# A change to a kernel

A Trainium2 kernel in raw Bass. Each change is traced through the code before it is run; then its result is given, and at the end why.

## The inputs

From the reference program:

~~~python
D_MODEL = 1024
BATCH = 1
SEQ = 128
DEPTH = 2
DEC_BATCH = 1
DEC_SEQ = 256
PAST_LEN = 128
GRID_W = 64
N_BRANCH = 4
BRANCH_W = D_MODEL // 4
HEAD_DIM = 64
Q_BLOCK = 128
NA_HEADS = BRANCH_W // HEAD_DIM
NA_WIN_R = 8
NA_WIN_C = 16
SWA_HEADS = BRANCH_W // HEAD_DIM
SWA_KV_HEADS = SWA_HEADS // 2
SWA_WINDOW = 128
SWA_BLOCK = 128
HY_WIDTH = BRANCH_W
HY_ORDER = 2
HY_FREQS = 16
HY_EMB = 1 + 2 * HY_FREQS
HY_HIDDEN = 64
HY_MIN_DECAY = 3.07
HY_MAX_DECAY = 15.35
DIFF_HD = 32
DIFF_HEADS = BRANCH_W // (2 * DIFF_HD)
D_FF = 128 * ((8 * D_MODEL // 3 + 127) // 128)
ROPE_BASE = 10000.0
EPS = 1e-6
NEG = -1e30
N_MOD = 9
NA_W = 3 * NA_HEADS * HEAD_DIM
SWA_QW = SWA_HEADS * HEAD_DIM
SWA_KVW = SWA_KV_HEADS * HEAD_DIM
SWA_W = SWA_QW + 2 * SWA_KVW
HY_IN_W = 3 * HY_WIDTH
DIFF_W = 3 * DIFF_HEADS * 2 * DIFF_HD
GATE_W = N_BRANCH * D_MODEL
SPLIT_IDX = (NA_W, NA_W + SWA_W, NA_W + SWA_W + HY_IN_W, NA_W + SWA_W + HY_IN_W + DIFF_W)
IN_W = SPLIT_IDX[-1] + GATE_W
~~~

The reference program's inputs, by name, type and shape:

~~~text
x_prompt: float32 [1, 128, 1024]
x_sample: float32 [1, 256, 1024]
cache_na_k: float32 [1, 2, 4, 128, 64]
cache_na_v: float32 [1, 2, 4, 128, 64]
cache_swa_k: float32 [1, 2, 2, 128, 64]
cache_swa_v: float32 [1, 2, 2, 128, 64]
cache_diff_k: float32 [1, 2, 4, 128, 64]
cache_diff_v: float32 [1, 2, 4, 128, 64]
c: float32 [1, 1024]
c_ctx: float32 [1024]
w_ada: float32 [2, 1024, 9216]
b_ada: float32 [2, 9216]
norm_ffn1: float32 [2, 1024]
norm_mix: float32 [2, 1024]
norm_ffn2: float32 [2, 1024]
final_norm: float32 [1024]
ffn1_w1: float32 [2, 1024, 2816]
ffn1_w3: float32 [2, 1024, 2816]
ffn1_w2: float32 [2, 2816, 1024]
ffn2_w1: float32 [2, 1024, 2816]
ffn2_w3: float32 [2, 1024, 2816]
ffn2_w2: float32 [2, 2816, 1024]
w_in: float32 [2, 1024, 6912]
w_branch: float32 [2, 4, 256, 1024]
w_out: float32 [2, 1024, 1024]
na_rpb: float32 [2, 4, 15, 31]
swa_sink: float32 [2, 4]
hy_short_w: float32 [2, 3, 768]
hy_short_b: float32 [2, 768]
hy_w1: float32 [2, 33, 64]
hy_b1: float32 [2, 64]
hy_w2: float32 [2, 64, 64]
hy_b2: float32 [2, 64]
hy_w3: float32 [2, 64, 1024]
hy_sin_freq: float32 [2, 64]
hy_log_decay: float32 [2, 1024]
hy_skip: float32 [2, 2, 256]
diff_lambda: float32 [2, 4, 32]
diff_subln: float32 [2, 64]
~~~

## The kernel

This version passes the check below. Parts that the changes do not touch are left out, as marked.

~~~python
import math
from contextlib import ExitStack
import numpy as np
import concourse.bass as bass
from concourse import mybir
F32 = mybir.dt.float32
F32R = mybir.dt.float32r
ALU = mybir.AluOpType
ACT = mybir.ActivationFunctionType
AX_X = mybir.AxisListType.X
D, T_CTX, T_DEN, DEPTH, PAST = 1024, 128, 256, 2, 128
GRID_W, WIN_R, WIN_C = 64, 8, 16
D_FF = 2816
P = 128
T = T_CTX + T_DEN
# ... lines 16 to 22 left out
GROUPS = ((0, T_CTX), (T_CTX, T))
# ... lines 24 to 46 left out
K_TM = K_NTN + 3
# ... lines 48 to 53 left out
V_FIN = V_NORM + DEPTH * 3 * C
V_SHORT = V_FIN + C
V_SKIP = V_SHORT + DEPTH * 24
# ... lines 57 to 66 left out
    def __init__(self, kind, n0, tiles, l=0, which=0, hp=0, ffn=0, q=0, third=0, iters=0, first=False):
        self.kind, self.n0, self.tiles, self.l, self.which, self.hp = kind, n0, tiles, l, which, hp
        self.ffn, self.q, self.third, self.iters, self.first = ffn, q, third, iters, first
def phases():
    out, n = [], 0
    def add(kind, tiles=0, **more):
# ... lines 73 to 75 left out
    def feed_forward(l, ffn):
        for third, fbs in enumerate(THIRDS):
            add("up", 2 * fbs, l=l, ffn=ffn, q=2 * l + ffn, third=third, iters=fbs // 2, first=third == 0)
            add("down", C, l=l, ffn=ffn, q=2 * l + ffn, third=third)
    for l in range(DEPTH):
        add("norm", l=l, which=0)
        feed_forward(l, 0)
        add("norm", l=l, which=1, hp=2 * l + 1)
        add("mix", N_PROJ + 5 * C, l=l)
        add("norm", l=l, which=2)
        feed_forward(l, 1)
    add("norm", l=DEPTH - 1, which=3)
# ... lines 88 to 114 left out
    for n0 in MIX_N0:
# ... lines 116 to 134 left out
def attention_steps(*kinds):
# ... lines 136 to 141 left out
    for kind, w in units:
# ... lines 143 to 164 left out
        else:
            out += [2.6, ("probs", kind, w)]
            if kind == SWA:
                out.append(("short", w))
# ... lines 169 to 211 left out
def mix_plan():
# ... lines 213 to 236 left out
    plan += paced(parts(proj[FILTER_TILES:16]), [("vk", 0), 0.8, ("vk", 1), 0.2, ("rope", 0), ("rope", 1)] + na[:cut]) + paced(parts(proj[16:]), rest)
    gates = [[("fused", i, n) for n in range(C)] for i in range(4)]
    both = attention_steps(SWA, DF)
    gate_parts = parts(gates[0] + gates[1] + gates[2])
    until = len(parts(gates[0] + gates[1])) + 1
    plan += paced(gate_parts[:until], both)
    hy = [("fold", 0), ("fold", 1), 0.4]
    for o in range(2):
        hy += [("ytok", o, 0), 1.0, ("ytok", o, 1), 1.3, ("spectrum", o, 0), ("spectrum", o, 1), 1.4, ("spectrum", o, 2), 2.6,
               ("conv", o, 0), ("conv", o, 1), (2.8, 2.0)[o]]
    hy += [("hyout", 0), ("hyout", 1), 0.5]
    plan += paced(gate_parts[until:], hy)
    plan += parts(gates[3])
    out = [parts([("out", c)]) for c in range(C)]
    plan += out[0][:PARTS - 1] + out[1][:1] + out[0][PARTS - 1:] + out[1][1:] + [("xsquare", 0)]
    for c in range(2, C):
        plan += out[c] + [("xsquare", c - 1)]
    return staged(plan)
def build(nc, w_main, w_fused, w_ada, c_rep, consts, vecs, lam, x_in, rope, bias, logdecay, kctx, vctx, mlp_w, mlp_w3, zt, dft,
          y_out, nk, nv):
    ctx = ExitStack()
    with ctx:
        def sb(name, shape, dt=F32):
            return ctx.enter_context(nc.sbuf_tensor(name, shape, dt))
        def sem(name):
            return ctx.enter_context(nc.semaphore(name))
        x = sb("x", [P, C, T])
        h_hi, h_lo = sb("h_hi", [P, C, H_PITCH], F32R), sb("h_lo", [P, C, H_PITCH], F32R)
        raw = sb("raw", [P, RING, 1280])
        hi, lo = sb("hi", [P, RING, 1280], F32R), sb("lo", [P, RING, 1280], F32R)
        kk = sb("kk", [P, K_COLS])
        vv = sb("vv", [P, V_COLS])
        mod = sb("mod", [P, N_MOD * C, 2])
        coef = sb("coef", [P, 3, C, 2])
        modb = sb("modb", [P, 2, C, 2])
        kt = sb("kt", [P, 5, 512])
        q_swa = sb("q_swa", [P, 2, T])
        vt = sb("vt", [P, 4, 640])
        areaM, areaE, areaF = sb("areaM", [P, 3072]), sb("areaE", [P, 3072]), sb("areaF", [P, 3072])
        pr = sb("pr", [P, 2, T])
        prT = sb("prT", [P, T + 2])
        diag = prT[:, 0:T].rearrange("p (b t) -> p b t", b=TB)
        rstd_row, rstd_one = prT[:, 0:T], prT[:, 0:T + 2]
        with nc.sbuf_tensor("o_hi", [P, 2, 2, T], F32R) as o_hi, nc.sbuf_tensor("o_lo", [P, 2, 2, T], F32R) as o_lo:
# ... lines 281 to 286 stand in the diff
        areaG = sb("areaG", [P, 2 * C * T])
        hy = areaG[:, 0:7 * T].rearrange("p (j t) -> p j t", t=T)
        q_df = areaG[:, 7 * T:9 * T].rearrange("p (j t) -> p j t", t=T)
        q_na = areaG[:, 9 * T:11 * T].rearrange("p (j t) -> p j t", t=T)
        v_all = areaG[:, 11 * T:16 * T].rearrange("p (j t) -> p j t", t=T)
        k_tok = areaG[:, 11 * T:11 * T + 640].rearrange("p (j t) -> p j t", t=P)
        ths = (q_na, q_na, q_na, areaE[:, 0:2 * T].rearrange("p (j t) -> p j t", t=T))
        late = areaG[:, 11 * T:11 * T + 1024]
        gateds = (None, v_all[:, 3:5, :], v_all[:, 3:5, :], areaE[:, 2 * T:4 * T].rearrange("p (j t) -> p j t", t=T))
        h_f = areaM[:, :].rearrange("p (c t) -> p c t", t=T)
        merged = h_f
        taps = areaM[:, 0:1536].rearrange("p (k s c) -> p k s c", k=TB, s=2)
        dft_t = areaM[:, 1536:1536 + 1280]
        swapped = areaM[:, 0:7 * T_DEN].rearrange("p (j t) -> p j t", t=T_DEN)
        na_bias = areaE[:, 0:2048].rearrange("p (b h k) -> p b h k", b=2, h=4)
        rope_t = areaE[:, 2048:3072].rearrange("p (j t) -> p j t", t=T_DEN)
        y_tok = areaE[:, 0:768].rearrange("p (k c) -> p k c", k=TB)
        spec = areaE[:, 768:2304].rearrange("p (f s c) -> p f s c", f=TB, s=2)
        spec_t = areaE[:, 2304:2816].rearrange("p (s c) -> p s c", s=2)
        sub_n, sub_o = areaE[:, 2304:2304 + T], areaE[:, 2304 + T:2304 + 2 * T]
        sq = areaF[:, :].rearrange("p (c t) -> p c t", t=T)
        sil = areaF[:, 0:2 * (T + 2)].rearrange("p (s t) -> p s t", t=T + 2)
        gf = areaF[:, 2 * (T + 2):4 * (T + 2)].rearrange("p (s t) -> p s t", t=T + 2)
        filt = areaF[:, :].rearrange("p (o f s c) -> p o f s c", o=2, f=TB, s=2)
        fw3 = areaF[:, 1536:2560]
        fg = areaF[:, 2560:2560 + T]
        rate = areaG[:, 0:1024]
        win = areaG[:, 1024:1536]
        hab = areaG[:, 1536:2048]
        z_t = areaG[0:HY_EMB, 2048:2048 + T]
        fw1 = areaG[0:HY_EMB, 2432:2496]
        fw2 = areaG[0:HY_HID, 2496:2624]
        f_inv = pr[:, :, :].rearrange("p a t -> p (a t)")[:, 0:512].rearrange("p (g c) -> p g c", g=2)
        head_raw = [areaG[:, 1024 * i:1024 * (i + 1)] for i in range(6)] + [areaM[:, 1024 * i:1024 * (i + 1)] for i in range(2)]
        head_rows = areaE[:, 0:2048].rearrange("p (q k) -> p q k", q=4)
        c_pad = kt[:, 0, 0:32 * C].rearrange("p (c m) -> p c m", m=32)
        pick = kt[:, 1, 0:2]
        ada_raw = [areaM[:, 1024 * i:1024 * (i + 1)] for i in range(ADA_SLOTS)]
        cond_rows = areaO[:, 0:2048].rearrange("p (g k) -> p g k", g=2)
        products = areaO[:, 2048:3072]
        prT_2 = {NA: areaO[:, 768:768 + T], SWA: areaE[:, 768:768 + T], DF: areaE[:, 768:768 + T]}
        pr_2 = areaE[:, 0:768].rearrange("p (a t) -> p a t", t=T)
        raw_row = pr[:, :, :].rearrange("p a t -> p (a t)")[:, 0:T + 2]
        lam_vecs = pr[:, :, :].rearrange("p a t -> p (a t)")[:, 0:DEPTH * 128]
        ident = kk[:, K_ID:K_ID + P]
        ones = kk[:, K_ONES:K_ONES + P]
        eps = kk[:, K_EPS:K_EPS + 1]
        bank0, bank1, ps_br, ps_o = (ctx.enter_context(nc.psum_tensor(n, [P, 512], F32)) for n in ("bank0", "bank1", "ps_br", "ps_o"))
        ps_att = ctx.enter_context(nc.psum_tensor("ps_att", [P, 4, 512], F32))
        banks = [bank0, bank1, ps_att[:, 0, :], ps_att[:, 1, :]]
        ps_s, ps_t = ps_att[:, 2, :], ps_att[:, 3, :]
        def bank(n):
            return banks[bank_of(n)]
        def att(ty, w, hh, m=0):
            return ps_att[:, 2 * hh + m if ty == DF else 2 * (w % 2) + hh, :]
        ss, rms, inv_rms = ps_o[:, T:T + TB], tiny[:, 16:16 + TB], tiny[:, 29:29 + TB]
        vecs_in, xn_ready = sem("vecs_in"), sem("xn_ready")
        taps_h, spec_prod, half_ready = sem("taps_h"), sem("spec_prod"), sem("half_ready")
        consts_in, raw_in = sem("consts_in"), [sem(f"raw_in{i}") for i in range(RING)]
        hi_ready, lo_ready, tile_done, drained = sem("hi_ready"), sem("lo_ready"), sem("tile_done"), sem("drained")
        cond_act, rows_in, rows_act = sem("cond_act"), sem("rows_in"), sem("rows_act")
        head_in = [sem(f"head_in{i}") for i in range(HEAD_SLOTS)]
        pad_zero, head_used, head_row = sem("pad_zero"), sem("head_used"), sem("head_row")
        pick_ready, head_done, head_mod, head_coef = sem("pick_ready"), sem("head_done"), sem("head_mod"), sem("head_coef")
        sq_sum = sem("sq_sum")
        coef_ready, raw_hi, raw_lo, raw_used = sem("coef_ready"), sem("raw_hi"), sem("raw_lo"), sem("raw_used")
        g_hi_ready, row_ready, late_in = sem("g_hi_ready"), sem("row_ready"), sem("late_in")
        ada_in, ada_done = [sem(f"ada_in{i}") for i in range(ADA_SLOTS)], sem("ada_done")
        silu_done, gf_ready, g_lo_ready = sem("silu_done"), sem("gf_ready"), sem("g_lo_ready")
        sq_ready, ss_ready, rms_ready = sem("sq_ready"), sem("ss_ready"), sem("rms_ready")
        diag_ready, rstd_ready = sem("diag_ready"), sem("rstd_ready")
        h_ready, h_hi_ready, h_lo_ready = sem("h_ready"), sem("h_hi_ready"), sem("h_lo_ready")
        dve_order, act_order = sem("dve_order"), sem("act_order")
        lam_exp, lam_dot = sem("lam_exp"), sem("lam_dot")
        mlp_in, tables_in = sem("mlp_in"), sem("tables_in")
        filt_in, ctx_in, bias_ready = sem("filt_in"), sem("ctx_in"), sem("bias_ready")
        mlp_mm, mlp_arg, mlp_sin = sem("mlp_mm"), sem("mlp_arg"), sem("mlp_sin")
        taps_mm, win_ready, taps_ready, abs_ready, sum_mm = (sem("taps_mm"), sem("win_ready"), sem("taps_ready"),
                                                             sem("abs_ready"), sem("sum_mm"))
        scale_ready, filt_mm, filt_ready = sem("scale_ready"), sem("filt_mm"), sem("filt_ready")
        t_ready, t_free = sem("t_ready"), sem("t_free")
        rot_ready, rope_done = sem("rot_ready"), sem("rope_done")
        vk_ready, vk_free, sink_ready = sem("vk_ready"), sem("vk_free"), sem("sink_ready")
        scores_ready, max_ready, exp_done, probs_ready = (
            sem("scores_ready"), sem("max_ready"), sem("exp_done"), sem("probs_ready"))
        values_done, o_hi_ready, o_lo_ready = sem("values_done"), sem("o_hi_ready"), sem("o_lo_ready")
# ... lines 373 to 378 stand in the diff
        t_index = {s: i for i, s in enumerate([s for s in plan if s[0] in ("turn", "subnorm", "ytok")])}
        T_PER = len(t_index)
        U_PER = 18
        def pair_no(l, ty, w):
            return U_PER * l + 6 * ty + w
        def column(base, ty, w, hh):
            a = base + 2 * hh if ty == DF else base + 2 * (w % 2) + hh
            return tiny[:, a:a + (2 if ty == DF else 1)]
        def turns_before(step):
            done = [t_index[s] + 1 for s in plan[:plan.index(step)] if s in t_index]
            if step[1] != DF and step[2]:
                done = done[:-1]
            return max(done, default=0)
        FUSED0 = N_PROJ
        def out_pair(branch, blk):
            return 2 * BRANCH_ORDER.index(branch) + blk
        def buf(branch):
            return BRANCH_ORDER.index(branch) % 2
        BR_OF = {NA: 0, SWA: 1, DF: 3}
        tiles = {("proj", k): k for k in range(RAW_TILES)}
        for step in plan:
            if step[0] in ("proj", "fused", "out"):
                tiles.setdefault(step[:-1], len(tiles))
        def tile_of(step):
            return tiles[("fused" if step[0] == "gate" else step[0], *step[1:-1])]
        def unit(w):
            return w // 3, w % 3
        def rope_of(j):
            return (q_swa[:, 0], q_swa[:, 1], kt[:, 2], q_df[:, 0], q_df[:, 1], kt[:, 3], kt[:, 4])[j][:, T_CTX:T]
        def fold(engine, blk):
            y, back = hy[:, blk, P:2 * P], hy[:, blk, T - 1:2 * P - 1:-1]
            engine.tensor_tensor(folds[:, blk, 0, :], y, back, ALU.add)
            return engine.tensor_tensor(folds[:, blk, 1, :], y, back, ALU.subtract)
        def keys(b):
            return (0, 128) if b == 0 else (128, 512)
        def fcount(p):
            return FB * p.q + sum(THIRDS[:p.third])
        def vcol(i):
            return vv[:, i:i + 1]
        block = ctx.enter_context(nc.Block())
        group_of = {m0 + k: g for g, (_, m0, count) in enumerate(ADA_GROUPS) for k in range(count)}
        ada_step = {m: n for n, ms in ADA_AT.items() for m in ms}
        def ada_slot(m):
# ... lines 422 to 480 left out
        def _(act):
            order = [0]
            def link(ins):
                order[0] += 1
                ins.then_inc(act_order, 1)
                act.wait_ge(act_order, order[0])
# ... lines 487 to 500 left out
            def x_square(c, drained_at):
                if drained_at is None:
                    act.wait_ge(consts_in, 32)
                else:
                    act.wait_ge(drained, drained_at)
                act.activation(sq[:, c, :], x[:, c, :], ACT.Square).then_inc(sq_ready, 1)
            def raw_high(p, c):
                k = nidx(p)
                act.wait_ge(coef_ready, k)
                for g, (t0, t1) in enumerate(GROUPS):
                    last = act.activation(h_hi[:, c, t0:t1], x[:, c, t0:t1], ACT.Identity, scale=coef[:, 0, c, g:g + 1])
# ... lines 512 to 525 left out
            def affine(p, c):
                act.wait_ge(xn_ready, C * full(p) + c + 1)
                for g, (t0, t1) in enumerate(GROUPS):
                    last = act.activation(h_f[:, c, t0:t1], sq[:, c, t0:t1], ACT.Identity, bias=modb[:, 1, c, g:g + 1],
                                          scale=coef[:, 0, c, g:g + 1])
                last.then_inc(h_ready, 1)
            def norm(p):
# ... lines 533 to 538 left out
                else:
# ... lines 540 to 542 left out
                    act.activation(tiny[:, 4:8], tiny[:, 0:4], ACT.Exp).then_inc(lam_exp, 1)
# ... lines 544 to 563 left out
            def up(p):
                def high(i):
                    if p.q:
                        act.wait_ge(gf_ready, fcount(p) + i - FB + 1)
                    else:
                        act.wait_ge(drained, p.n0 + 2 * i + 2)
                    act.activation(g_hi[:, i, :], gf[:, i % 2, 0:T], ACT.Copy).then_inc(g_hi_ready, 1)
                for j in range(p.tiles):
# ... lines 572 to 574 left out
                    if p.q == 0 and j % 2 == 0:
# ... lines 576 to 578 left out
                        if fcount(p) + i >= 2:
                            act.wait_ge(drained, n - 2)
                        act.activation(sil[:, s, 0:T], bank(n)[:, 0:T], ACT.Silu).then_inc(silu_done, 1)
                    elif p.q and j % 2:
                        act.wait_ge(drained, n)
                        for g, (t0, t1) in enumerate(GROUPS):
                            last = act.activation(sil[:, s, t0:t1], sil[:, s, t0:t1], ACT.Silu, bias=sil[:, s, T + g:T + g + 1])
# ... lines 586 to 604 left out
            def mix(p):
# ... lines 606 to 608 left out
                for step in plan:
# ... lines 610 to 616 left out
                    elif kind == "gate":
                        at, i, n = p.n0 + tile_of(step), step[1], step[2]
                        act.wait_ge(tile_done, at + 1)
                        act.wait_ge(drained, at - 1)
# ... lines 621 to 629 left out
                    elif kind == "taps":
                        _, o, tk = step
                        q = 6 * l + 3 * o + tk
                        if o == 0 and tk == 0:
                            act.wait_ge(mlp_in, 16 * 4 * (l + 1))
                            link(act.activation(rate, rate, ACT.Exp))
# ... lines 636 to 646 left out
                    elif kind == "vk":
# ... lines 648 to 651 left out
                        order[0] += 1
# ... lines 653 to 668 left out
                    elif kind == "turn":
# ... lines 670 to 672 left out
                        for hh, dst in enumerate((prT, prT_2[ty])):
# ... lines 674 to 701 left out
                    elif kind == "hyout":
                        blk = step[1]
                        act.wait_ge(y_ready, 6 * l + 4 + blk + 1)
                        act.wait_ge(tile_done, p.n0 + FUSED0 + 2 * C)
                        act.activation(o_hi[:, buf(2), blk, :], hy[:, blk, :], ACT.Copy).then_inc(o_hi_ready, 1)
# ... lines 707 to 716 left out
        def _(dve):
            order = [0]
            def link(ins):
                order[0] += 1
                ins.then_inc(dve_order, 1)
                dve.wait_ge(dve_order, order[0])
# ... lines 723 to 731 left out
            for l in range(DEPTH):
                for i in range(2):
                    a = 128 * l + 64 * i
                    link(dve.tensor_tensor(prT[:, 0:32], lam_vecs[:, a:a + 32], lam_vecs[:, a + 32:a + 64], ALU.mult))
                    link(dve.tensor_reduce(tiny[:, 2 * l + i:2 * l + i + 1], prT[:, 0:32], AX_X, ALU.add))
            dve.memset(prT[:, T:T + 2], 1.0)
            dve.memset(tiny[:, 28:29], 0.0).then_inc(lam_dot, 1)
            def lambdas():
              dve.wait_ge(lam_exp, 1)
              for l in range(DEPTH):
                nl = tiny[:, 24 + l:25 + l]
                link(dve.tensor_tensor(nl, tiny[:, 5 + 2 * l:6 + 2 * l], tiny[:, 4 + 2 * l:5 + 2 * l], ALU.subtract))
                link(dve.tensor_scalar(nl, nl, LAM_INIT[l], None, ALU.subtract))
                link(dve.tensor_scalar(tiny[:, 26 + l:27 + l], vcol(V_SUBLN + l), 1.0 - LAM_INIT[l], None, ALU.mult))
            def modulation(l, v, slot):
# ... lines 747 to 752 left out
                link(dve.tensor_tensor(modb[:, slot], mod[:, C * v:C * (v + 1), :], b, ALU.add))
            def residual_gate(l, v):
                modulation(l, v, 0)
                link(dve.tensor_scalar(coef[:, 2], modb[:, 0], 0.5, None, ALU.mult))
            def scale_and_shift(p):
# ... lines 758 to 760 left out
                link(dve.scalar_tensor_tensor(coef[:, 0], modb[:, 0], 1.0, w, ALU.add, ALU.mult))
                modulation(p.l, (SH1, SH2, SH3)[p.which], 1)
            def raw_shift(p):
                scale_and_shift(p)
                link(dve.tensor_copy(h_hi[:, :, T:T + 2], modb[:, 1]))
                dve.tensor_tensor(h_lo[:, :, T:T + 2], modb[:, 1], h_hi[:, :, T:T + 2].bitcast(F32), ALU.subtract).then_inc(coef_ready, 1)
            def raw_low(p, c):
                dve.wait_ge(raw_hi, C * (nidx(p) - 1) + c + 1)
                for g, (t0, t1) in enumerate(GROUPS):
                    last = dve.scalar_tensor_tensor(h_lo[:, c, t0:t1], x[:, c, t0:t1], coef[:, 0, c, g:g + 1],
                                                    h_hi[:, c, t0:t1].bitcast(F32), ALU.mult, ALU.subtract)
                last.then_inc(raw_lo, 1)
            def raw_norm(p):
# ... lines 774 to 787 left out
                def drain(j):
                    dst, s = proj_place(j)
                    dve.wait_ge(tile_done, p.n0 + j + 1)
                    dve.wait_ge(drained, p.n0 + j)
                    link(dve.tensor_tensor(raw_row, bank(p.n0 + j)[:, 0:T + 2], rstd_one, ALU.mult))
                    for g, (t0, t1) in enumerate(GROUPS):
                        last = dve.tensor_scalar(dst[:, t0:t1], raw_row[:, t0:t1], raw_row[:, T + g:T + g + 1], s, ALU.add, ALU.mult)
                    last.then_inc(drained, 1)
                for c in range(C):
                    dve.tensor_tensor(sq[:, c, :], x[:, c, :], rstd_row, ALU.mult).then_inc(xn_ready, 1)
# ... lines 798 to 810 left out
            def norm(p):
# ... lines 812 to 815 left out
                def reciprocal_root():
                    dve.wait_ge(rms_ready, k + 1)
                    link(dve.reciprocal(inv_rms, rms))
                    dve.tensor_tensor(diag, ident.unsqueeze(1).broadcast_to([P, TB, P]), inv_rms.unsqueeze(2).broadcast_to([P, TB, P]),
                                      ALU.mult).then_inc(diag_ready, 1)
                if k == 0:
                    dve.wait_ge(consts_in, 32)
                    dve.tensor_reduce(pick, ident.rearrange("p (i m) -> p m i", m=32)[:, 0:2, :], AX_X, ALU.add).then_inc(pick_ready, 1)
# ... lines 824 to 830 left out
                def scaled(c):
                    dve.tensor_tensor(sq[:, c, :], x[:, c, :], ps_o[:, 0:T], ALU.mult).then_inc(xn_ready, 1)
                if p.which == 3:
                    for c in range(C):
                        dve.scalar_tensor_tensor(h_f[:, c, :], x[:, c, :], vcol(V_FIN + c), ps_o[:, 0:T], ALU.mult, ALU.mult).then_inc(y_fin, 1)
# ... lines 836 to 841 left out
                dve.tensor_copy(tiny[:, 30:31], modb[:, 1, 0, 0:1]).then_inc(head_coef, 1)
# ... lines 843 to 851 left out
            def up(p):
                for j in range(p.tiles):
# ... lines 854 to 857 left out
                    if p.q and j % 2 == 0:
# ... lines 859 to 861 left out
                        dve.tensor_tensor(sil[:, s, :], b[:, 0:T + 2], rstd_one, ALU.mult).then_inc(drained, 1)
                        if j:
                            gate_up(p, f - 1)
                    elif p.q:
                        dve.wait_ge(tile_done, n + 1)
                        dve.wait_ge(g_lo_ready, f - 1)
                        dve.tensor_tensor(gf[:, s, :], b[:, 0:T + 2], rstd_one, ALU.mult).then_inc(drained, 1)
                    elif j % 2:
# ... lines 870 to 873 left out
                        dve.tensor_tensor(gf[:, s, 0:T], sil[:, s, 0:T], b[:, 0:T], ALU.mult).then_inc(drained, 2)
# ... lines 875 to 877 left out
            def gate_up(p, f):
# ... lines 879 to 881 left out
                dve.wait_ge(drained, p.n0 + 2 * i + 2)
                for g, (t0, t1) in enumerate(GROUPS):
                    last = dve.scalar_tensor_tensor(gf[:, s, t0:t1], gf[:, s, t0:t1], gf[:, s, T + g:T + g + 1], sil[:, s, t0:t1],
                                                    ALU.add, ALU.mult)
                last.then_inc(gf_ready, 1)
            def modulations(n):
                for m in ADA_AT.get(n, ()):
# ... lines 889 to 894 left out
                    for g, out in enumerate((products, ada_raw[slot])):
                        last = dve.scalar_tensor_tensor(out, ada_raw[slot], 1.0, cond_rows[:, g, :], ALU.mult, ALU.mult,
                                                        accum_out=mod[:, a, g:g + 1])
                    last.then_inc(ada_done, 1)
            def add_to_x(n, c):
                dve.wait_ge(tile_done, n + 1)
                for g, (t0, t1) in enumerate(GROUPS):
                    xs = x[:, c, t0:t1]
                    last = dve.scalar_tensor_tensor(xs, bank(n)[:, t0:t1], coef[:, 2, c, g:g + 1], xs, ALU.mult, ALU.add)
                last.then_inc(drained, 1)
# ... lines 905 to 924 left out
            def proj_place(k):
# ... lines 926 to 943 left out
                return hy[:, k - 15, :], 1.0
            def mix(p):
# ... lines 946 to 948 left out
                for step in plan:
# ... lines 950 to 957 left out
                    elif kind == "proj":
# ... lines 959 to 963 left out
                        dve.tensor_scalar(dst, bank(p.n0 + k)[:, 0:T], s, None, ALU.mult).then_inc(drained, 1)
                    elif kind == "gate":
# ... lines 966 to 976 left out
                        dve.scalar_tensor_tensor(dst, ths[i][:, n % 2, :], 1.0, ps_br[:, 0:T], ALU.add, ALU.mult).then_inc(drained, 1)
                        if i:
                            dve.wait_ge(drained, at + 1)
                            if a:
                                dve.wait_ge(merged_done, a)
                            dve.tensor_tensor(merged[:, n, :], merged[:, n, :], dst, ALU.add).then_inc(merged_done, 1)
                    elif kind == "merged":
                        if step[1] == 0:
                            dve.wait_ge(kv_out, 16 * 6 * (l + 1))
                        if step[1] == 1:
                            dve.wait_ge(drained, p.n0 + N_PROJ + 3 * C)
# ... lines 988 to 995 left out
                    elif kind == "sinmlp":
# ... lines 997 to 1003 left out
                        link(dve.tensor_scalar(f_arg, ps_s[rows, 0:T], b, f, ALU.add, ALU.mult))
                        link(dve.tensor_scalar(f_turn, f_arg, 1.0 / (2 * math.pi), ROUND, ALU.mult, ALU.add))
                        link(dve.tensor_scalar(f_turn, f_turn, ROUND, None, ALU.subtract))
                        for part in (TWO_PI_A, TWO_PI_B, TWO_PI_C):
                            link(dve.scalar_tensor_tensor(f_arg, f_turn, -part, f_arg, ALU.mult, ALU.add))
                        dve.tensor_scalar(f_arg, f_arg, PI_DOWN, -PI_DOWN, ALU.min, ALU.max).then_inc(mlp_arg, 1)
                    elif kind == "taps":
# ... lines 1011 to 1014 left out
                        ins = dve.tensor_tensor(win, (ps_s, ps_br)[q % 2][:, :], win, ALU.mult)
                        if tk < 2:
                            link(ins)
                            ins = dve.tensor_scalar(win[:, 256:512], win[:, 256:512], kk[:, K_TM + tk:K_TM + tk + 1], None, ALU.mult)
                        ins.then_inc(taps_h, 1)
                    elif kind == "tapadd":
                        _, o, tk = step
                        dve.wait_ge(abs_ready, 6 * l + 3 * o + tk + 1)
                        dve.tensor_tensor(hab[:, 0:256], hab[:, 0:256], hab[:, 256:512], ALU.add).then_inc(half_ready, 1)
                    elif kind == "scale":
                        o = step[1]
                        dve.wait_ge(sum_mm, 6 * l + 3 * (o + 1))
                        for g, L in enumerate((T_CTX, T_DEN)):
                            order[0] += 1
                            dve.tensor_scalar(f_inv[:, g, :], ps_t[:, 256 * g:256 * (g + 1)], EPS, float(L), ALU.add, ALU.mult).then_inc(dve_order, 1)
                        dve.wait_ge(dve_order, order[0])
                        dve.reciprocal(f_inv, f_inv).then_inc(scale_ready, 1)
                    elif kind == "filter":
# ... lines 1033 to 1039 left out
                        dve.tensor_tensor(filt[:, o, fc], psx, inv, ALU.mult).then_inc(filt_ready, 1)
                    elif kind == "rope":
                        j = step[1]
                        half = 16 if j < 3 else 8
                        dve.wait_ge(drained, p.n0 + ROPE_TILE[j] + 1)
                        dve.stream_shuffle(swapped[:, j, :], rope_of(j), [i ^ half for i in range(32)]).then_inc(rot_ready, 1)
                    elif kind == "scores":
# ... lines 1047 to 1050 left out
                        for hh in range(2):
                            ps, nm = att(ty, w, hh), column(8, ty, w, hh)
                            if ty == NA and b:
                                dve.wait_ge(bias_ready, l + 1)
                                link(dve.tensor_tensor(ps[:, 0:256], ps[:, 0:256], na_bias[:, b - 1, 2 * blk + hh, :], ALU.add))
                            if ty == SWA and b:
                                c0 = 128 if b == 1 else 0
                                link(dve.tensor_tensor(ps[:, c0:c0 + P], ps[:, c0:c0 + P], kk[:, K_SWM + P * (b - 1):K_SWM + P * b], ALU.add))
                            src = ps_att[:, 2 * hh:2 * hh + 2, 0:k1 - k0] if ty == DF else ps[:, 0:k1 - k0]
                            red = dve.tensor_reduce(nm, src, AX_X, ALU.max, negate=True)
                            if ty == SWA:
                                link(red)
                                sink = vcol(V_SINK + 4 * l + blk + 2 * hh)
                                link(dve.scalar_tensor_tensor(nm, sink, -1.0, nm, ALU.mult, ALU.min))
                                red = dve.tensor_tensor(column(20, ty, w, hh), sink, nm, ALU.add)
                            red.then_inc(max_ready, 1)
                    elif kind == "probs":
                        _, ty, w = step
                        nk_ = keys(unit(w)[1])[1] - keys(unit(w)[1])[0]
                        for hh in range(2):
                            dve.wait_ge(exp_done, 2 * pair_no(l, ty, w) + hh + 1)
                            rs, rr, dst = column(12, ty, w, hh), column(16, ty, w, hh), pr[:, hh, 0:nk_]
                            if ty == SWA:
                                link(dve.tensor_tensor(rs, rs, column(20, ty, w, hh), ALU.add))
                            link(dve.reciprocal(rr, rs))
                            last = dve.tensor_scalar(dst, dst, rr[:, 0:1], None, ALU.mult)
                            if ty == DF:
                                link(last)
                                link(dve.tensor_scalar(rr[:, 1:2], rr[:, 1:2], tiny[:, 24 + l:25 + l], None, ALU.mult))
                                last = dve.scalar_tensor_tensor(dst, pr_2[:, hh, 0:nk_], rr[:, 1:2], dst, ALU.mult, ALU.add)
                        last.then_inc(probs_ready, 1)
                    elif kind == "outs":
                        _, ty, blk = step
                        br = BR_OF[ty]
                        dve.wait_ge(o_hi_ready, 8 * l + out_pair(br, blk) + 1)
                        dve.tensor_tensor(o_lo[:, buf(br), blk, :], ps_o[:, 0:T], o_hi[:, buf(br), blk, :].bitcast(F32), ALU.subtract).then_inc(o_lo_ready, 1)
                    elif kind == "subinv":
                        _, blk, b = step
                        if b == 0:
                            dve.wait_ge(t_free, T_PER * l + t_index[("subnorm", blk)] + 1)
                        link(dve.reciprocal(sub_n[:, P * b:P * (b + 1)], sub_n[:, P * b:P * (b + 1)]))
                        if b == TB - 1:
                            dve.scalar_tensor_tensor(sub_n, sub_o, tiny[:, 26 + l:27 + l], sub_n, ALU.mult, ALU.mult).then_inc(onorm_ready, 1)
                    elif kind == "subout":
# ... lines 1095 to 1112 stand in the diff
                        Y = (ps_s, ps_o)[q % 2][:, :].rearrange("p (s c) -> p s c", s=2)
                        Fr, Fs = (filt[:, o, fc, s:s + 1, :].broadcast_to([P, 2, 256]) for s in range(2))
                        dve.wait_ge(spec_mm, q + 1)
                        if o:
                            dve.wait_ge(conv_mm, 4 * l + 2)
                        if q:
                            dve.wait_ge(spec_ready, q)
                        dve.tensor_tensor(spec[:, fc], Y, Fr, ALU.mult)
                        dve.tensor_tensor(spec_t, Y, Fs, ALU.mult).then_inc(spec_prod, 1)
                    elif kind == "conv":
# ... lines 1123 to 1128 stand in the diff
                        link(dve.scalar_tensor_tensor(y[:, 2 * P:T], y[:, 2 * P:T], skip, ps[:, 2 * P - 1:P - 1:-1], ALU.mult, ALU.add))
                        order[0] += 1
                        dve.tensor_tensor(y[:, P:2 * P], y[:, P:2 * P], ps[:, 2 * P:T], ALU.add).then_inc(dve_order, 1)
                        link(dve.tensor_tensor(y[:, 2 * P:T], y[:, 2 * P:T], ps[:, T - 1:2 * P - 1:-1], ALU.subtract))
                        ins = dve.tensor_tensor(y, y, gate, ALU.mult)
                        if o == 0:
                            link(ins)
                            fold(dve, blk).then_inc(y_ready, 1)
                        else:
                            ins.then_inc(y_ready, 1)
                        dve.wait_ge(y_ready, 6 * l + 2 + 2 * o + blk + 1)
                    elif kind == "hyout":
                        blk = step[1]
                        dve.wait_ge(o_hi_ready, 8 * l + out_pair(2, blk) + 1)
                        dve.tensor_tensor(o_lo[:, buf(2), blk, :], hy[:, blk, :], o_hi[:, buf(2), blk, :].bitcast(F32), ALU.subtract).then_inc(o_lo_ready, 1)
            for p in PHASES:
                if p.kind == "norm":
                    norm(p)
                elif p.kind == "up":
                    up(p)
                elif p.kind == "down":
                    down(p)
                    dve.wait_ge(drained, p.n0 + p.tiles)
                else:
                    mix(p)
# ... lines 1154 to 1159 stand in the diff
                        f = fcount(p) + s
                        pool.wait_ge(g_hi_ready, f + 1 + 2 * i)
                        at = bass.ds(s + 2 * i, 1)
                        pool.tensor_tensor(g_lo[:, at, :].rearrange("p a t -> p (a t)"), gf[:, s, 0:T],
                                           g_hi[:, at, :].rearrange("p a t -> p (a t)").bitcast(F32), ALU.subtract).then_inc(g_lo_ready, 1)
            def norm(p):
                k = nidx(p)
                for c in range(1, C if is_raw(p) else C - 1):
                    pool.wait_ge(sq_ready, C * k + c + 1)
                    if c > 1:
                        pool.wait_ge(sq_sum, sums_before(k) + c - 1)
                    pool.tensor_tensor(sq[:, 0, :], sq[:, 0, :], sq[:, c, :], ALU.add).then_inc(sq_sum, 1)
                if p.which == 3 or p.which != 1 and is_raw(p):
                    return
                if p.which == 1:
                    l = p.l
                    pool.wait_ge(tile_done, p.n0)
                    pool.dma_start(z_t, zt).then_inc(mlp_in, 16)
                    pool.dma_start(fw1, mlp_w[l, 0:HY_EMB, 0:64]).then_inc(mlp_in, 16)
                    pool.dma_start(fw2, mlp_w[l, 0:HY_HID, 64:192]).then_inc(mlp_in, 16)
                    pool.dma_start(rate, logdecay[l]).then_inc(mlp_in, 16)
                for c in range(C):
                    pool.wait_ge(h_hi_ready, C * p.hp + c + 1)
                    pool.tensor_tensor(h_lo[:, c, 0:T], h_f[:, c, :], h_hi[:, c, 0:T].bitcast(F32), ALU.subtract).then_inc(h_lo_ready, 1)
            def layer_loads(l):
                if l:
                    pool.wait_ge(tile_done, MIX_N0[l - 1] + N_PROJ + 5 * C)
                else:
                    pool.wait_ge(head_mod, 1)
                pool.dma_start(areaE[:, 0:2048], bias[l]).then_inc(ctx_in, 16)
                pool.dma_start(areaE[:, 2048:3072], rope).then_inc(ctx_in, 16)
                pool.dma_start(kt[:, :, T:512], kctx[l]).then_inc(ctx_in, 16)
                pool.dma_start(vt[:, 3, :], vctx[l]).then_inc(ctx_in, 16)
                pool.wait_ge(ctx_in, 64 * (l + 1))
                m = kk[:, K_NAM:K_NAM + 256].unsqueeze(1).broadcast_to([P, 8, 256])
                b8 = areaE[:, 0:2048].rearrange("p (b k) -> p b k", b=8)
                if l == 0:
                    pool.wait_ge(tables_in, 16)
                pool.tensor_tensor(b8, b8, m, ALU.add).then_inc(bias_ready, 1)
            def mix(p):
                l = p.l
                pool.wait_ge(h_lo_ready, C * (2 * l + 1) + C)
                pool.dma_start(fw3, mlp_w3[l]).then_inc(filt_in, 16)
                pool.dma_start(dft_t, dft).then_inc(filt_in, 16)
                for step in plan:
                    if step[0] == "vk" and step[1] in (1, 2, 4):
                        ty = (1, 2, 4).index(step[1])
                        a, b = ((0, 2), (2, 3), (3, 5))[ty]
                        pool.wait_ge(vk_free, 5 * l + step[1] + 1)
                        src = k_tok[:, a:b, :].rearrange("p j t -> p (j t)").rearrange("p (h d) -> p h d", d=64)
                        pool.dma_start(nk[ty][l].rearrange("h s d -> s h d"), src).then_inc(kv_out, 16)
                        src = vt[:, 0, P * a:P * b].rearrange("p (h d) -> p h d", d=64)
                        pool.dma_start(nv[ty][l].rearrange("h s d -> s h d"), src).then_inc(kv_out, 16)
# ... lines 1213 to 1218 stand in the diff
                        cos, sin = (rope_t[:, 0], rope_t[:, 1]) if j < 3 else (rope_t[:, 2], rope_t[:, 3])
                        pool.wait_ge(ctx_in, 64 * (l + 1))
                        pool.wait_ge(rot_ready, 7 * l + j + 1)
                        pool.tensor_tensor(turned, turned, sin, ALU.mult)
                        pool.tensor_tensor(tgt, tgt, cos, ALU.mult).then_inc(parts_ready, 1)
                        pool.wait_ge(parts_ready, 7 * l + j + 1)
                        pool.tensor_tensor(tgt, tgt, turned, ALU.add).then_inc(rope_done, 1)
                    elif step[0] == "taps":
                        _, o, tk = step
                        q = 6 * l + 3 * o + tk
                        pool.wait_ge(taps_h, q + 1)
                        if o:
                            pool.wait_ge(filt_mm, 6 * l + 3)
                        pool.tensor_tensor(taps[:, tk, 0, :], win[:, 0:256], win[:, 256:512], ALU.add)
                        pool.tensor_tensor(taps[:, tk, 1, :], win[:, 0:256], win[:, 256:512], ALU.subtract).then_inc(taps_ready, 1)
                    elif step[0] == "fold":
                        pool.wait_ge(y_ready, 6 * l + step[1] + 1)
                        fold(pool, step[1]).then_inc(fold_ready, 1)
                    elif step[0] == "spectrum":
                        _, o, fc = step
                        q = 6 * l + 3 * o + fc
                        Z = spec[:, fc]
                        pool.wait_ge(spec_prod, q + 1)
                        pool.tensor_tensor(Z[:, 0, :], Z[:, 0, :], spec_t[:, 1, :], ALU.subtract)
                        pool.tensor_tensor(Z[:, 1, :], Z[:, 1, :], spec_t[:, 0, :], ALU.add).then_inc(spec_ready, 1)
            for p in PHASES:
                if p.kind == "norm":
                    norm(p)
                elif p.kind == "up":
                    if p.first and p.ffn == 0:
                        layer_loads(p.l)
                    if p.first and p.ffn == 1:
                        pool.wait_ge(kv_out, 16 * 6 * (p.l + 1))
                    up(p)
                elif p.kind == "mix":
                    mix(p)
            pool.wait_ge(kv_out, 16 * 6 * DEPTH)
        @block.tensor
        def _(pe):
            def ready(base, rep=0):
                pe.wait_ge(lo_ready, base + 1 + 4 * rep)
                if LAST_IN_BANK[base] >= 0:
                    pe.wait_ge(drained, LAST_IN_BANK[base] + 1 + 4 * rep)
            def tile(base, a_hi, a_lo, chunks, cols, before=None, off=0, out=None, count=True, only=None, used=None):
                slot = base % RING
                dst = (bank(base) if out is None else out)[:, 0:cols]
                for c in range(chunks) if only is None else only:
# ... lines 1266 to 1268 left out
                    for k, (wt, ac) in enumerate(((hi, a_hi), (hi, a_lo), (lo, a_hi))):
# ... lines 1270 to 1327 left out
            def first_blocks(p, norm=None):
                n = p.n0
                for c in range(C + max(LAGS)):
# ... lines 1331 to 1334 left out
                    for j, lag in enumerate(LAGS):
# ... lines 1336 to 1377 left out
            def mix(p):
                l = p.l
                def have(k):
                    pe.wait_ge(drained, p.n0 + k + 1)
# ... lines 1382 to 1384 left out
                for step in plan:
# ... lines 1386 to 1396 left out
                    elif kind == "fused":
# ... lines 1398 to 1404 left out
                        pe.wait_ge(drained, at)
# ... lines 1406 to 1416 left out
                    elif kind == "pair":
# ... lines 1418 to 1425 left out
                        if l:
                            pe.wait_ge(drained, p.n0)
# ... lines 1428 to 1496 left out
                    elif kind == "values":
# ... lines 1498 to 1508 left out
                        for i, ch in enumerate(chunks):
                            for hh, src in enumerate((prT, prT_2[ty])):
# ... lines 1511 to 1521 left out
                    elif kind == "ytok":
                        _, o, blk = step
                        pe.wait_ge(y_ready, 6 * l + 2 * o + blk + 1)
# ... lines 1525 to 1527 left out
                        for tk in range(TB):
                            src = folds[:, blk, tk - 1, :] if tk else hy[:, blk, 0:P]
                            last = pe.transpose(ps_t[:, P * tk:P * (tk + 1)], src, ident)
                        last.then_inc(t_ready, 1)
                    elif kind == "spectrum":
# ... lines 1533 to 1538 left out
                        if o:
                            pe.wait_ge(y_ready, 6 * l + 4)
# ... lines 1541 to 1588 left out
def shape_constants():
# ... lines 1590 to 1609 left out
    for s, sign in enumerate((1, -1)):
# ... lines 1611 to 1636 left out
def kernel(**inp):
# ... lines 1638 to 1654 left out
    for p in PHASES:
        if p.kind == "up":
            w1, w3 = (blocks(a[f"ffn{p.ffn + 1}_{w}"][p.l]) for w in ("w1", "w3"))
            fb = sum(THIRDS[:p.third])
            for i in range(THIRDS[p.third]):
                w_main[at], w_main[at + 1] = w1[fb + i], w3[fb + i]
# ... lines 1661 to 1666 left out
        elif p.kind == "mix":
# ... lines 1668 to 1674 left out
            for i, br in enumerate(BRANCH_ORDER):
# ... lines 1676 to 1695 left out
    for l in range(DEPTH):
        v[:, V_BADA + 72 * l:V_BADA + 72 * (l + 1)] = cols(a["b_ada"][l])
        for i, nm in enumerate(("norm_ffn1", "norm_mix", "norm_ffn2")):
            v[:, V_NORM + 24 * l + 8 * i:V_NORM + 24 * l + 8 * (i + 1)] = cols(a[nm][l])
        short = np.stack([cols(a["hy_short_w"][l, i]) for i in range(3)] + [cols(a["hy_short_b"][l])], 2)
        v[:, V_SHORT + 24 * l:V_SHORT + 24 * (l + 1)] = short.reshape(P, 24)
        v[:, V_SKIP + 4 * l:V_SKIP + 4 * (l + 1)] = np.concatenate([cols(a["hy_skip"][l, o]) for o in range(2)], 1)
        for i, nm in enumerate(("hy_sin_freq", "hy_b1", "hy_b2")):
# ... lines 1704 to 1724 left out
    ins = [nc.dram_tensor(k, w.shape, mybir.dt.from_np(w.dtype), kind="ExternalInput").ap() for k, w in arrays.items()]
# ... lines 1726 to 1730 left out
    build(nc, *ins, y_out, [kv["nak"], kv["swak"], kv["diffk"]], [kv["nav"], kv["swav"], kv["diffv"]])
# ... lines 1732 to 1735 left out
~~~

## The check

Each version is built for the chip and then run in the instruction-level simulator with its race detector on. The run must end, and the outputs must be finite and agree with the reference within bounds. A version can fail by a data race, a semaphore race, a deadlock, NaN or inf, wrong values, a read of memory that it has not written, or a refusal by the build. The simulator fills memory that was never written with NaN and refuses most reads of bytes that still belong to an earlier tile.

## Change 1, to the kernel above

~~~diff
--- before.py
+++ after.py
@@ -281,6 +281,7 @@
             pass
         areaO = sb("areaO", [P, 8 * T])
         tiny = sb("tiny", [P, 32])
+        short_t = areaM[:, 1792:1792 + T]
         folds = sb("folds", [P, 2, 2, P])
         with nc.sbuf_tensor("g_hi", [P, C, T], F32R) as g_hi, nc.sbuf_tensor("g_lo", [P, C, T], F32R) as g_lo:
             pass
@@ -373,6 +374,7 @@
         osq_ready, onorm_ready = sem("osq_ready"), sem("onorm_ready")
         merged_done, th_ready = sem("merged_done"), sem("th_ready")
         y_ready, spec_mm, spec_ready, conv_mm = sem("y_ready"), sem("spec_mm"), sem("spec_ready"), sem("conv_mm")
+        short_ready, pool_order = sem("short_ready"), sem("pool_order")
         fold_ready, parts_ready = sem("fold_ready"), sem("parts_ready")
         out_done, kv_out, y_fin = sem("out_done"), sem("kv_out"), sem("y_fin")
         plan = mix_plan()
@@ -1095,18 +1097,6 @@
                         blk = step[1]
                         dve.wait_ge(o_hi_ready, 8 * l + out_pair(3, blk) + 1)
                         dve.tensor_tensor(o_lo[:, buf(3), blk, :], sub_n, o_hi[:, buf(3), blk, :].bitcast(F32), ALU.subtract).then_inc(o_lo_ready, 1)
-                    elif kind == "short":
-                        j = step[1]
-                        z, u = hy[:, j, :], hy[:, j + 1, :]
-                        w0, w1, w2, b = (vcol(V_SHORT + 24 * l + 4 * j + i) for i in range(4))
-                        dve.wait_ge(drained, p.n0 + 16 + j + 1)
-                        link(dve.tensor_scalar(z, u, w1, b, ALU.mult, ALU.add))
-                        for w, shift in ((w0, -1), (w2, 1)):
-                            for t0, t1 in GROUPS:
-                                a0, a1 = (t0 + 1, t1) if shift < 0 else (t0, t1 - 1)
-                                link(dve.scalar_tensor_tensor(z[:, a0:a1], u[:, a0 + shift:a1 + shift], w, z[:, a0:a1], ALU.mult, ALU.add))
-                        if j in (0, 1):
-                            dve.memset(tiny[:, 28:29], 0.0).then_inc(y_ready, 1)
                     elif kind == "spectrum":
                         _, o, fc = step
                         q = 6 * l + 3 * o + fc
@@ -1123,6 +1113,8 @@
                         _, o, blk = step
                         y, gate = hy[:, blk, :], hy[:, 2 + 2 * o + blk, :]
                         dve.wait_ge(conv_mm, 4 * l + 2 * o + blk + 1)
+                        if o + blk == 0:
+                            dve.wait_ge(short_ready, l + 1)
                         skip, ps = vcol(V_SKIP + 4 * l + 2 * o + blk), (ps_s, ps_o)[blk]
                         order[0] += 1
                         dve.scalar_tensor_tensor(y[:, 0:2 * P], y[:, 0:2 * P], skip, ps[:, 0:2 * P], ALU.mult, ALU.add).then_inc(dve_order, 1)
@@ -1154,6 +1146,11 @@
                     dve.wait_ge(drained, p.n0 + p.tiles)
         @block.gpsimd
         def _(pool):
+            order = [0]
+            def link(ins):
+                order[0] += 1
+                ins.then_inc(pool_order, 1)
+                pool.wait_ge(pool_order, order[0])
             def up(p):
                 with pool.Fori(0, p.iters) as i:
                     for s in range(2):
@@ -1213,6 +1210,22 @@
                     elif step[:2] == ("gate", 0) and step[2] == 0:
                         pool.wait_ge(kv_out, 16 * 6 * (l + 1))
                         pool.dma_start(late, consts[:, K_LATE:K_ALL]).then_inc(late_in, 16)
+                    elif step[0] == "short":
+                        j = step[1]
+                        z, u = hy[:, j, :], hy[:, j + 1, :]
+                        w0, w1, w2, b = (vcol(V_SHORT + 24 * l + 4 * j + i) for i in range(4))
+                        pool.wait_ge(drained, p.n0 + 16 + j + 1)
+                        link(pool.tensor_scalar(z, u, w1, b, ALU.mult, ALU.add))
+                        for w, shift in ((w0, -1), (w2, 1)):
+                            link(pool.tensor_scalar(short_t, u, w, None, ALU.mult))
+                            for g, (t0, t1) in enumerate(GROUPS):
+                                a0, a1 = (t0 + 1, t1) if shift < 0 else (t0, t1 - 1)
+                                ins = pool.tensor_tensor(z[:, a0:a1], z[:, a0:a1], short_t[:, a0 + shift:a1 + shift], ALU.add)
+                                link(ins)
+                        if j in (0, 1):
+                            pool.memset(tiny[:, 31:32], 0.0).then_inc(y_ready, 1)
+                        if j == 5:
+                            pool.memset(tiny[:, 31:32], 0.0).then_inc(short_ready, 1)
                     elif step[0] == "rope":
                         j = step[1]
                         tgt, turned = rope_of(j), swapped[:, j, :]
~~~

### Trace

1. The hunks in order.
 - a. Adds the view `short_t = areaM[:, 1792:1792 + T]`, T = 384, so columns 1792 to 2175.
 - b. Adds semaphores `short_ready` and `pool_order`.
 - c. Removes the DVE branch for `short`, with its `drained` wait, its linked chain and its `y_ready` increments for j = 0, 1.
 - d. At the first `conv` of a layer DVE waits `short_ready >= l + 1`.
 - e. Gives the Pool queue an `order` counter and `link`.
 - f. Adds the `short` branch on Pool: it reads `hy[:, j + 1]` and `vv`, writes `hy[:, j]` and `short_t`, and memsets `tiny[:, 31:32]`.

2. Operands. `pool.tensor_scalar(z, u, w1, b, ALU.mult, ALU.add)` takes SBUF tensors and two fp32 [P, 1] scalars. The other operations are `tensor_tensor` and `memset` on SBUF. The Trainium skill's GPSIMD page forbids PSUM to that engine, and no PSUM is touched. This closes.

3. Inputs of the first trip, j = 0. `proj_place` returns `hy[:, k - 15, :]`, so tile 16 fills `hy[:, 1]`, which is u. `pool.wait_ge(drained, p.n0 + 16 + j + 1)` is p.n0 + 17, the count after tile 16. For j = 5, u is `hy[:, 6]` from tile 21, and the wait is p.n0 + 22. For j > 0, the row z = `hy[:, j]` was last read as u by trip j - 1, whose arithmetic instructions are all linked. The constants in `vv` were loaded and used by DVE before those drains.

4. Shift arithmetic. For shift -1 and group (0, 128), a0:a1 = 1:128 and `short_t` is read at 0:127. For (128, 384), 129:384 reads 128:383. For shift +1 the targets are 0:127 and 128:383, reading 1:128 and 129:384. `short_t` is wholly written by the preceding linked `tensor_scalar`, so no read is unwritten and the sum equals the old formula up to rounding.

5. Are Pool instructions ordered among themselves? Every arithmetic instruction passes through `link`, so each add waits for the multiply, and the second multiply waits for the adds reading the first `short_t`. The memset follows a completed link, so `y_ready` reports a finished row.

6. `y_ready` counts. In layer 0 Pool raises it to 1 and 2; folds wait 1 and 2. DVE `conv` raises it to 3, 4, 5, 6, starting behind `conv_mm`, which follows the transposes waiting on `y_ready`. Layer 1 begins at 6 and needs 7 and 8. No other increment can stand in. `short_ready` is 1 after layer 0's j = 5 and 2 after layer 1's; the `conv` wait matches and covers gate rows `hy[:, 2]` to `hy[:, 5]`.

7. Does `tiny[:, 31:32]` collide? `inv_rms` is `tiny[:, 29:29 + TB]`, and with TB = 3 that includes column 31. The preceding norm's DVE uses come before the projection drains that Pool waits for. The following norm's write comes after DVE has waited on `short_ready`, and all memsets up to that of j = 5 are behind links. The column is shared in time but ordered.

8. Who owns columns 1792 to 2175? `swapped` ends at 7 * 256 = 1792, so rotary scratch is clear of it. `dft_t` covers 1536 to 2815 and contains all of it. Its filter readers are in omitted PE lines; those steps belong to the earlier filter work. `merged = h_f` is all 3072 columns: row 4 is 1536 to 1919, row 5 is 1920 to 2303. Hence `short_t` shares 1792 to 1919 with row 4 and 1920 to 2175 with row 5.

9. Is `merged` alive when the shorts run? `attention_steps` emits `out.append(("short", w))` after each SWA probs. `both = attention_steps(SWA, DF)` is paced with `gate_parts[:until]`, holding all of gates[0] and gates[1]. The gate branch prints `dve.tensor_tensor(merged[:, n, :], merged[:, n, :], dst, ALU.add)` for i = 1, so `merged[:, n]` must carry gate 0's result first. `gateds[0]` is `None`, consistent with gate 0 writing `merged` itself, though that destination line is left out.

10. What orders the two engines? Pool's short waits only for `drained` at p.n0 + 17 to p.n0 + 22, all projections, plus its own links. Gate results come at p.n0 + N_PROJ onwards. DVE's only new wait on the shorts is in `conv`, after both gate sets. The printed gate waits are `drained` and `merged_done`, neither of which Pool raises for a short. Its matmul input comes through `tile_done`. Folds and `ytok` also follow in the later `hy` list, so `y_ready` gives no earlier order.

11. Middle trip. Sixteen gate tiles, if spread evenly over twelve units, would put gate (0, 4) and (0, 5) near SWA units 3 to 4. Pool at j = 4 or 5 writes 1792:2176, while DVE may write rows 4 and 5, with no edge in either direction. If Pool is late, finite scratch replaces merged sums; if it is early, bytes may survive, but the pair is still unordered. The same lack of order meets the printed gate 1 additions. Could a rotary or `kv_out` wait supply an edge? The `late` DMA and its `kv_out` wait sit at gate (0, 0), before the later shorts; positions of the DF rotary steps are left out.

12. Weighing. Arithmetic, counts and semaphores hold. The `short_t` alias does not: it lies in `merged` rows 4 and 5 during gates 0 and 1, where the shorts on Pool and writes on DVE have no semaphore between them. The race detector should meet that pair before any output comparison; wrong values are the secondary outcome. The forecast is a data race in `areaM`.

Verdict before the run: it fails with a data race (chance of passing: 4 in 100).

### Result

The version failed with a data race.

~~~text
RaceCondition: Single-core race (core 0)
WRITE(areaM) without proper synchronization with prior op READ(areaM) which is Pool instruction #148, but this WRITE is only synchronized with Pool instructions through #106.
Prior Instruction I-8875 :  PL TensorTensor wait:S[pool_order]>=37 out=[dt.float32@areaG_set+1921:[[6144, 128], [1, 127]]] in=[dt.float32@areaG_set+1921:[[6144, 128], [1, 127]], dt.float32@areaM_set+1792:[[3072, 128], [1, 127]]] op=AluOpType.add  update:S[pool_order]++1
Current Instruction I-5133 : DVE TensorScalarPtr wait:S[tile_done]>=95 out=[dt.float32@areaM_set+1536:[[3072, 128], [1, 384]]] in=[dt.float32@areaG_set+3456:[[6144, 128], [1, 384]], 1, dt.float32@ps_br_set:[[512, 128], [1, 384]]] op0=AluOpType.add reverse0=False op1=AluOpType.mult reverse1=False apply_transpose=False is_tensor_scalar_addr=False is_scalar_tensor_tensor=True is_tensor_tensor_scan=False negate_second_output=False  update:S[drained]++1
~~~

## Trying a fix

Steps 8 to 11 found it: DVE I-5133 writes `merged` row 4 (1536:1920) without waiting for Pool #148, the j = 5 add reading `short_t` at 1792. Columns 1152:1536 of `areaE` suit, given edges after NA bias reads and before `spec` writes.

~~~diff
--- before.py
+++ after.py
@@ -282,5 +282,5 @@
         areaO = sb("areaO", [P, 8 * T])
         tiny = sb("tiny", [P, 32])
-        short_t = areaM[:, 1792:1792 + T]
+        short_t = areaE[:, 1152:1152 + T]
         folds = sb("folds", [P, 2, 2, P])
         with nc.sbuf_tensor("g_hi", [P, C, T], F32R) as g_hi, nc.sbuf_tensor("g_lo", [P, C, T], F32R) as g_lo:
@@ -1104,4 +1104,6 @@
                         Fr, Fs = (filt[:, o, fc, s:s + 1, :].broadcast_to([P, 2, 256]) for s in range(2))
                         dve.wait_ge(spec_mm, q + 1)
+                        if o + fc == 0:
+                            dve.wait_ge(short_ready, l + 1)
                         if o:
                             dve.wait_ge(conv_mm, 4 * l + 2)
@@ -1114,6 +1116,4 @@
                         y, gate = hy[:, blk, :], hy[:, 2 + 2 * o + blk, :]
                         dve.wait_ge(conv_mm, 4 * l + 2 * o + blk + 1)
-                        if o + blk == 0:
-                            dve.wait_ge(short_ready, l + 1)
                         skip, ps = vcol(V_SKIP + 4 * l + 2 * o + blk), (ps_s, ps_o)[blk]
                         order[0] += 1
@@ -1216,4 +1216,5 @@
                         w0, w1, w2, b = (vcol(V_SHORT + 24 * l + 4 * j + i) for i in range(4))
                         pool.wait_ge(drained, p.n0 + 16 + j + 1)
+                        pool.wait_ge(probs_ready, pair_no(l, SWA, 0))
                         link(pool.tensor_scalar(z, u, w1, b, ALU.mult, ALU.add))
                         for w, shift in ((w0, -1), (w2, 1)):
~~~

`short_t` leaves `merged`. It clears `pr_2` and both SWA and DF `prT_2`, which end at 1152. The `probs_ready` wait puts Pool behind the NA bias reads, and `short_ready` now precedes the first `spec` write and still precedes `conv`. The risks are an areaE user in left-out lines, and a count or deadlock if the NA units do not fill the first six probabilities of a layer. The printed `pair_no` makes that unlikely. Chance of passing: 85 in 100.

The patched version passed the check.

The run confirms that the six shorts pass the check with `short_t` in `areaE[:, 1152:1536]`; it was not run on a chip. The patch cures the fault: the scratch leaves `merged`, and two waits guard its new columns. It gives up any overlap of the shorts with the scores and probabilities of the NA units. No run tested either wait alone. Columns 1536:1920 of `areaE` would likely serve under the same waits. That no left-out line uses 1536:1920 while the shorts run is a guess.

## Why change 1 failed

Scratch inside a shared area needs a semaphore edge, direct or through other steps, to every other user of its columns that runs on another engine. The rule comes from the Trainium skill's architecture page: engines run in parallel, and unsynchronised access to the same memory is a real hazard. Before the change, `scalar_tensor_tensor` multiplied and added in place, on the DVE queue that also carries the gates, so there was no scratch. A chip has the same missing edge: scratch could replace merged sums, or gate data could enter `hy`.

The trace in hindsight. Step 10 decided it, on the alias found in step 8. The `y_ready` values of step 6 hold on a recount: 1 to 6 in layer 0 and from 7 on in layer 1.

Step 9 inferred gate 0's destination from `gateds[0]` because the line is left out; the output at `areaM` + 1536 settles it. Step 11's placing near "SWA units 3 to 4" is an estimate, since `paced` is left out. Its extension to the "gate 1 additions" stays open, because the DF rotary positions are left out. Step 8's filter readers of `dft_t` also rest on omitted lines.

The `short_ready` wait stood in `conv`, where it covers the gate rows of `hy` but not the scratch. The patched version has it at the first `spectrum` of a layer, ahead of the `spec` writes, and it still covers `conv`.

To carry over. When work moves to another engine and gains a scratch view inside a shared area, list every other view of those columns and the steps interleaved with the work, and find a wait or an explicit drain, direct or through other steps, that orders each pair, two steps of Pool included. A wait placed at the consumer of the result does not protect the scratch bytes used earlier.
